# A change to a kernel

A Trainium2 kernel in raw Bass. Each change is traced through the code before it is run; then its result is given, and at the end why.

## The inputs

From the reference program:

~~~python
D_MODEL = 1024
BATCH = 1
SEQ = 512
DEPTH = 1
N_Q_HEADS = 16
N_KV_HEADS = 2
HEAD_DIM = 64
Q_GROUP = N_Q_HEADS // N_KV_HEADS
WINDOW = 128
BLOCK = 128
ATTN_W = N_Q_HEADS * HEAD_DIM
KV_W = N_KV_HEADS * HEAD_DIM
N_BUCKETS = 32
MAX_DISTANCE = 128
LRU_W = D_MODEL
LRU_BLOCKS = 8
LRU_BW = LRU_W // LRU_BLOCKS
CONV_W = 4
LRU_C = 8.0
N_EXPERTS = 16
N_GROUPS = 4
EXPERTS_PER_GROUP = N_EXPERTS // N_GROUPS
TOP_K = 2
EXPERT_FF = 512
ALPHA = (2 * DEPTH) ** 0.25
BETA = (8 * DEPTH) ** -0.25
LN_EPS = 1e-5
IN_SPLITS = (ATTN_W, KV_W, KV_W, LRU_W, LRU_W, D_MODEL, D_MODEL)
IN_W = sum(IN_SPLITS)
kernel_name = "hybrid_swa_rglru_grouped_moe_deepnorm_adaln"
~~~

The reference program's inputs, by name, type and shape:

~~~text
x: float32 [1, 512, 1024]
c: float32 [1, 1024]
ada_w: float32 [1, 1024, 6144]
ada_b: float32 [1, 6144]
w_in: float32 [1, 1024, 5376]
attn_sink: float32 [1, 16]
rel_bias: float32 [32, 16]
conv_w: float32 [1, 4, 1024]
conv_b: float32 [1, 1024]
lru_wa: float32 [1, 8, 128, 128]
lru_ba: float32 [1, 1024]
lru_wx: float32 [1, 8, 128, 128]
lru_bx: float32 [1, 1024]
lru_lambda: float32 [1, 1024]
w_out: float32 [1, 1024, 1024]
ln1_g: float32 [1, 1024]
ln1_b: float32 [1, 1024]
router_w: float32 [1024, 16]
router_b: float32 [16]
moe_w_gate: float32 [1, 16, 1024, 512]
moe_w_up: float32 [1, 16, 1024, 512]
moe_w_down: float32 [1, 16, 512, 1024]
ln2_g: float32 [1, 1024]
ln2_b: float32 [1, 1024]
~~~

## The kernel

This version passes the check below. Parts that the changes do not touch are left out, as marked.

~~~python
import math
from contextlib import ExitStack
import numpy as np
import concourse.bass as bass
from concourse import mybir
ALU = mybir.AluOpType
ACT = mybir.ActivationFunctionType
AX = mybir.AxisListType
F32 = mybir.dt.float32
F32R = mybir.dt.float32r
BF16 = mybir.dt.bfloat16
I32 = mybir.dt.int32
U32 = mybir.dt.uint32
P = 128
D = 1024
KT = D // P
T = 512
NT = T // P
NQ, HD = 16, 64
WIN = 128
NBUCKET, MAXDIST = 32, 128
NE, GRP, EPG = 16, 4, 4
FF = 512
FT = FF // P
ALPHA = 2 ** 0.25
EPS = 1e-5
LRU_C = 8.0
MASKED = -1e30
COL_Q, COL_K, COL_V, COL_LX = 0, 1024, 1152, 1280
COL_LG, COL_GA, COL_GB = 2304, 3328, 4352
TILES = ([("k", 0, COL_K), ("v", 0, COL_V)]
         + [("lx", i, COL_LX + P * i) for i in range(KT)]
         + [("q", i, COL_Q + P * i) for i in range(KT)]
         + [("lg", i, COL_LG + P * i) for i in range(KT)]
         + [("gb", i, COL_GB + P * i) for i in range(KT)]
         + [("ga", i, COL_GA + P * i) for i in range(KT)])
NPROJ = len(TILES)
AT = {(kind, i): s for s, (kind, i, _) in enumerate(TILES)}
NSLOT = NPROJ + 1
SPLITS = ([[s + 2] for s in range(39)] + [[41, 42], [43, 44], [45, 46], [47, 48], [49]])
OUT_ORDER = [(t, k) for t in range(2) for k in range(KT)] + [(2, 0), (3, 0), (2, 1), (3, 1)] + [(t, k) for t in (2, 3) for k in range(2, KT)]
NU = 16
START = [13 + (3 * n) // 2 for n in range(NU)]
UNIT_AT = {s: n for n, s in enumerate(START)}
NA2 = 16
A2_BUFS = 3
A2_AT = [3 + (10 * n) // NA2 for n in range(NA2)]
SUB = 32
NOVER = 31
NBLK = NE + NOVER
TCOL = NBLK + 5
NSLOTS = 3
C_ID, C_LOW, C_HOT, C_TOK, C_EXP, C_LT, C_GT, C_COLG, C_SEL, C_END = 0, 128, 256, 640, 644, 660, 676, 692, 693, 709
C_IOTA, C_ROW, C_FLIP = C_END, C_END + 64, C_END + 64 + P
FIRST, MORE, LAST, NUM = 0, NE, 2 * NE, 3 * NE
def constants():
    c = np.zeros((P, C_END + 64 + 2 * P), np.float32)
    c[:, C_ID:C_ID + P] = np.eye(P)
    c[:, C_LOW:C_LOW + P] = np.triu(np.ones((P, P)), 1)
    dist = np.arange(383) - 127
    exact = NBUCKET // 2
    d = np.maximum(dist, 0)
    df = np.maximum(d, 1).astype(np.float32)
    large = exact + (np.log(df / exact) / math.log(MAXDIST / exact) * (NBUCKET - exact)).astype(np.int32)
    bucket = np.where(d < exact, d, np.minimum(large, NBUCKET - 1))
    for j in range(383):
        if 0 <= dist[j] < WIN:
            c[bucket[j], C_HOT + j] = 1.0
        else:
            c[NBUCKET, C_HOT + j] = MASKED
    c[NBUCKET, C_HOT + 383] = MASKED
    c[:, C_TOK:C_TOK + NT] = np.arange(P)[:, None] + P * np.arange(NT)[None]
    c[:, C_EXP:C_EXP + NE] = np.arange(NE)
    i, j = np.arange(4)[:, None], np.arange(4)[None]
    c[:, C_LT:C_LT + 16] = np.where(i < j, 0.0, np.where(i > j, np.finfo(np.float32).tiny, 3e38)).ravel()
    c[:, C_SEL:C_SEL + NE] = np.arange(P)[:, None] % 32 == np.arange(NE)[None]
    c[:, C_COLG] = np.arange(P) // SUB
    c[:, C_IOTA:C_IOTA + 64] = np.arange(64)
    c[:, C_FLIP:C_FLIP + P] = np.eye(P)[::-1]
    c[:, C_ROW:C_ROW + P] = np.arange(P) % SUB
    return c
def hybrid_layer(nc, x, c, ada_w, ada_b, w_in, attn_sink, rel_bias, conv_w, conv_b, lru_wa, lru_ba,
                 lru_wx, lru_bx, lru_lambda, w_out, ln1_g, ln1_b, router_w, router_b, moe_w_gate,
                 moe_w_up, moe_w_down, ln2_g, ln2_b, consts, out):
    def dram(name, shape, dt=F32):
        return nc.dram_tensor(name, shape, dt, kind="Internal").ap()
# ... lines 87 to 91 left out
    with ctx:
        base = 16512
        top = [base]
        def region(nbytes):
            at = top[0]
            top[0] += nbytes
            assert top[0] <= 229344, top[0]
            return at
        def at(offset, name, shape, dt=F32):
            size = 4 * int(np.prod(shape[1:]))
            assert offset + size <= 229344, name
            return nc.alloc_sbuf_tensor_at(name, shape, dt, offset=offset), offset + size
        KB = 1024
        R_S = region(5 * KB + 768)
        R_A = region(16 * KB)
        R_B = region(16 * KB)
        R_W = region(36 * KB)
        R_Q = region(16 * KB)
        R_U = region(32 * KB)
        R_Y = region(16 * KB)
        R_Z = region(32 * KB)
        R_T = region(38 * KB)
        def small(name, shape, dt=F32):
            t, end = at(small.at, name, shape, dt)
            small.at = (end + 31) // 32 * 32
            assert small.at <= R_A
            return t
        small.at = R_S
        cst = small("cst", [P, C_END])
        ident = cst[:, C_ID:C_ID + P]
        ones = small("ones", [P, P])
        pcol = small("pcol", [P, 64])
        k8 = small("k8", [P, KT])
# ... lines 125 to 215 left out
        def route(name, shape, dt=F32):
            t, route.at = at(route.at, name, shape, dt)
            route.at = (route.at + 31) // 32 * 32
            return t
        route.at = R_A
        rw = small("rw_sb", [P, KT, 32])
        rbr = small("rbr_sb", [1, NE])
        lg_ = route("lg_", [P, NT, NE])
        sc = route("sc", [P, NT, NE])
        cge = route("cge", [P, 256])
        cgt = route("cgt", [P, 256])
        rank = route("rank", [P, NT * GRP, EPG])
        sel = route("sel", [P, NT * GRP, EPG])
        gsc = route("gsc", [P, NT, GRP])
        grank = route("grank", [P, NT, GRP])
        mm = route("mm", [P, NT, NE], BF16)
        low_b = route("low_b", [P, P], BF16)
        ones_b = route("ones_b", [P, P], BF16)
        r2 = route("r2", [P, 2, NT, NE])
        t128 = route("t128", [P, 2, NT, NE])
        cntq = route("cntq", [P, NE])
        ovc = route("ovc", [P, NE])
        ovi = route("ovi", [P, NE])
        ovs = route("ovs", [P, NE])
        ctrlf = route("ctrlf", [P, NUM + 1])
        wr = route("wr", [P, 2, NT])
        wsum = route("wsum", [P, NT])
        pr = route("pr", [P, 2, NT])
        fr = route("fr", [P, 2, NT])
        wb = route("wb", [P, 2, NT])
        yrf = route("yrf", [P, 2, NT])
        red = route("red", [P, 2, NT])
        prq = route("prq", [P, 2, NT])
        iota = route("iota", [P, 64 + P])
        at_pos = route("at_pos", [P, 2, NT, P], F32R)
        at_blk = route("at_blk", [P, 2, NT, TCOL], F32R)
        at_w = route("at_w", [P, 2, NT, TCOL])
        wtok = route("wtok", [P, 2, NT])
        assert route.at <= R_A + 16 * KB, route.at - R_A
        wgu, wdn = [], []
        for i, homes in enumerate(((R_Q, R_U + 16 * KB, R_Y), (R_Z, R_Z + 16 * KB, R_T), (R_B, R_W, R_W + 16 * KB))):
            wgu.append([at(homes[m], f"w{'gu'[m]}{i}", [P, KT, FF])[0] for m in range(2)])
            wdn.append(at(homes[2], f"wd{i}", [P, FT, D])[0])
        assert R_Z + 32 * KB == R_T and R_B + 16 * KB == R_W
        wg_first = wgu[0][0]
        wgu[0][0] = at(R_A, "wg0_later", [P, KT, FF])[0]
        o = R_T + 16 * KB
        xring = []
        for i in range(2):
            t_, o = at(o, f"xring{i}", [P, 256])
            xring.append(t_)
        xs, o = at(o, "xs", [P, KT, SUB])
        hsil, o = at(o, "hsil", [P, 256])
        h_sb, o = at(o, "h_sb", [P, FF // 4])
        hT, o = at(o, "hT", [P, FT, SUB])
        ysb = [at(R_W + 32 * KB + KB * i, f"ysb{i}", [P, 256])[0] for i in range(4)]
        gate2c, o = at(o, "gate2c", [P, 256])
        wcol, o = at(o, "wcol", [P, 64])
        g1r, o = at(o, "g1r", [P, D])
        b1r, o = at(o, "b1r", [P, D])
        idx, o = at(o, "idx", [P, TCOL], U32)
        o = (o + 31) // 32 * 32
        ctrl, o = at(o, "ctrl", [P, NUM + 1], I32)
        assert o <= R_T + 38 * KB
        g2r, _ = at(R_Q, "g2r", [P, D])
        be2r, _ = at(R_Q + 4 * KB, "be2r", [P, D])
        fsum = small("fsum", [P, NT, 3])
        fin = [[at(home + 4 * KB * i, f"fin{i}{j}", [P, D])[0] for j, home in enumerate((R_A, R_U + 16 * KB, R_Y))]
               for i in range(NT)]
        psum = ctx.enter_context(nc.psum_tensor("psum", [P, 8, 512], F32))
        bank = [psum[:, i, :] for i in range(8)]
        scores = psum[:, 2:4, :].rearrange("p a (b s) -> p a b s", b=2)
        ptps = psum[:, 4:6, :].rearrange("p a (b h q) -> p a b h q", b=2, h=2)
        XB = (1, 2, 3, 5)
        def sem(name):
            return ctx.enter_context(nc.semaphore(name))
        id_in, const_in, param_in, adab_in, small_in = (sem(n) for n in ("id_in", "const_in", "param_in", "adab_in", "small_in"))
        x_in = [sem(f"x_in{c}") for c in range(2)]
        ada1_sem = [sem(f"ada1_in{j}") for j in range(8)]
        ada2_sem = [sem(f"ada2_in{j}") for j in range(A2_BUFS)]
        raw_in = [sem(f"raw_in{i}") for i in range(3)]
        gu_in = [[sem(f"gu_in{i}_{half}") for half in range(2)] for i in range(NSLOTS)]
        dn_in = [sem(f"dn_in{i}") for i in range(NSLOTS)]
        gath = [sem(f"gath{i}") for i in range(2)]
# ... lines 300 to 309 left out
        names = """setup_done pcol_ps bvec_ps xT_ps u_even u_odd mod1_ps mod1_sb u_hi u_lo split_hi split_lo proj_ps evac
            pcol_sb exp_small dve_order c_done bvec_sb conv_done lr_ps li_ps er_done ti_done
            ix_done ta_done m2_done sqrt_done h_done sc_ps mod1_row logit_done exp_done pt_ps pt_sb o_ps pn_done
            ya_done sq_done g_arg g_tanh gelu_done yb_done y_done y_hi y_lo ada2_used
            mod2_raw mod2_row wout_ps wo_used ln_sqrt_in ln_sqrt x1_done u2_done u2T_ps u2T_sb part_ps part_sb logits_ps
            rt_exp_in rt_exp m_done pos_ps ctrl_done pool_went pe_went y_zero z_done idx_ready onehots idx_ps slotw wcol_ps
            fin_z fin_s fin_sqrt xs_rdy gu_ps silu_done h_done_m
            hT_sb d_ps y_ev fin_n fin_out v_ps v_sb idn_done pool_in t_done a2_done route_done exp_table x1_sum x1_mean""".split()
        S = {n: sem(n) for n in names}
# ... lines 319 to 325 left out
        y_v = y_d.rearrange("r (g n) -> g r n", g=4)
        def load_gate_up(sp, e, slot, half):
            ks = slice(4 * half, 4 * half + 4)
            for m, v in enumerate((wg_v, wu_v)):
                sp.dma_start(wgu[slot][m][:, ks, :], v[e][:, ks, :]).then_inc(gu_in[slot][half], 16)
        def load_down(sp, e, slot):
            for half in range(2):
                sp.dma_start(wdn[slot][:, 2 * half:2 * half + 2, :], wd_v[e][:, half, :, :]).then_inc(dn_in[slot], 16)
        @block.sync
        def _(sp):
# ... lines 336 to 338 left out
            def load_x(q):
                sp.dma_start(x_sb[:, :, 512 * q:512 * q + 512], x_v[:, :, 512 * q:512 * q + 512]).then_inc(x_in[q], 16)
            def load_tile(t):
                if t >= 3:
                    sp.wait_ge(S["split_lo"], t - 2)
                if t < NPROJ:
                    col = TILES[t][2]
                    sp.dma_start(raw[t % 3][:, :].rearrange("p (k n) -> p k n", k=KT),
                                 w_in_v[:, :, col:col + P]).then_inc(raw_in[t % 3], 16)
                else:
                    k = t - NPROJ
                    sp.dma_start(raw[t % 3][:, :], w_out[0, k * P:(k + 1) * P, :]).then_inc(raw_in[t % 3], 16)
# ... lines 351 to 358 left out
            def load_bias(hg):
                if hg >= 2:
                    sp.wait_ge(S["logit_done"], 4 * (hg - 1))
                for par in range(2):
                    src = bass.AP(bias_vec_d.tensor, (4 * hg + par) * 384, [[1, P], [2 * 384, 2], [1, 256]])
                    sp.dma_start(bias[hg % 2][:, par, :, :], src).then_inc(bias_in[hg % 2], 16)
# ... lines 365 to 385 left out
            def row_of(i):
                return mod_flat[i * D:(i + 1) * D].partition_broadcast(P)
            sp.wait_ge(S["proj_ps"], NPROJ - 2)
            sp.dma_start(gate1r[:, :], row_of(0)).then_inc(rows_in, 16)
# ... lines 390 to 396 left out
            for half in range(2):
                ks = slice(4 * half, 4 * half + 4)
                sp.dma_start(wg_first[:, ks, :], wg_v[0][:, ks, :]).then_inc(gu_in[0][half], 16)
                sp.dma_start(wgu[0][1][:, ks, :], wu_v[0][:, ks, :]).then_inc(gu_in[0][half], 16)
            load_down(sp, 0, 0)
            def piece(e, slot, m, half):
                ks = slice(4 * half, 4 * half + 4)
                sp.dma_start(wgu[slot][m][:, ks, :], (wg_v, wu_v)[m][e][:, ks, :]).then_inc(gu_in[slot][half], 16)
            for m in range(2):
                for half in range(2):
                    sp.wait_ge(S["wo_used"], 2 * m + half + 1)
                    piece(1, 1, m, half)
            for half in range(2):
                sp.wait_ge(S["wo_used"], 5 + half)
                sp.dma_start(wdn[1][:, 2 * half:2 * half + 2, :], wd_v[1][:, half, :, :]).then_inc(dn_in[1], 16)
            sp.wait_ge(S["wo_used"], KT)
            sp.dma_start(iota[:, :], consts[:, C_IOTA:C_IOTA + 64 + P]).then_inc(iota_in, 16)
            for g in range(4):
                sp.dma_start(gate2c[32 * g:32 * g + 32, :],
                             mod_flat[2 * D + 256 * g:2 * D + 256 * g + 256].partition_broadcast(32)).then_inc(ln1_in, 16)
            for half in range(2):
                piece(2, 2, 0, half)
            sp.wait_ge(S["part_ps"], 3)
            sp.wait_ge(S["fin_n"], NT)
            for t in range(2):
                sp.wait_ge(u2_st[t], 16)
            for half in range(2):
                piece(2, 2, 1, half)
            sp.wait_ge(S["u2_done"], NT)
            sp.wait_ge(u2_st[2], 16)
            load_down(sp, 2, 2)
            sp.wait_ge(S["logits_ps"], NT)
            sp.dma_start(g1r[:, :], ln1_g[0].partition_broadcast(P)).then_inc(ln1_in, 16)
            sp.dma_start(b1r[:, :], ln1_b[0].partition_broadcast(P)).then_inc(ln1_in, 16)
            sp.wait_ge(S["ctrl_done"], 1)
            sp.wait_ge(S["wcol_ps"], 1)
            sp.wait_ge(S["route_done"], 1)
            for half in range(2):
                piece(3, 0, 0, half)
            def last_block(i):
                return sp.value_load(ctrl[0:1, i], min_val=0, max_val=NBLK - 1)
            def refill(e, slot, last):
                sp.wait_ge(S["gu_ps"], last + 1)
                for half in range(2):
                    if slot > 0:
                        piece(e, slot, 0, half)
                    piece(e, slot, 1, half)
                sp.wait_ge(S["d_ps"], last + 1)
                load_down(sp, e, slot)
            with sp.Fori(1, 5) as trip:
                for slot in range(NSLOTS):
                    refill(3 * trip + slot, slot, last_block(bass.ds(3 * trip + (LAST + slot - 3), 1)))
                last = last_block(bass.ds(3 * trip + LAST, 1))
                sp.wait_ge(S["gu_ps"], last + 1)
                for half in range(2):
                    piece(3 * trip + 3, 0, 0, half)
            refill(15, 0, last_block(slice(LAST + 12, LAST + 13)))
            sp.dma_start(g2r[:, :], ln2_g[0].partition_broadcast(P)).then_inc(rows_in, 16)
            sp.dma_start(be2r[:, :], ln2_b[0].partition_broadcast(P)).then_inc(rows_in, 16)
            for t in range(NT):
                sp.wait_ge(S["fin_out"], t + 1)
                sp.dma_start(out[0, t * P:(t + 1) * P, :], fin[t][0][:, :]).then_inc(out_st, 16)
            sp.wait_ge(out_st, 16 * NT)
        @block.gpsimd
        def _(pool):
            pool.dma_start(rbs[0:NBUCKET, :], rel_bias).then_inc(S["pool_in"], 16)
            pool.dma_start(sinkt[:, :], attn_sink[0].partition_broadcast(P)).then_inc(S["pool_in"], 16)
            pool.wait_ge(S["u_lo"], 1)
            pool.dma_start(flip[:, :], consts[:, C_FLIP:C_FLIP + P]).then_inc(flip_in, 16)
            pool.wait_ge(S["proj_ps"], 1)
            for n in range(NA2):
                j, half = n // 2, n % 2
                if n == A2_BUFS:
                    for h in range(2):
                        for g in range(4):
                            lo_ = 2 * D + (4 * h + g) * 512
                            gg = (g + 2 * h) % 4
                            pool.dma_start(adab2[32 * gg:32 * gg + 32, h, :],
# ... lines 475 to 496 left out
            def gather(par):
                pool.indirect_dma_start(xring[par][:, :], None, u2_g,
                                        bass.IndirectOffsetOnAxis(ap=idn[par][:, 0:1], axis=0)).then_inc(gath[par], 16)
            for par in range(2):
                pool.tensor_copy(idn[par][:, :], idx[:, par:par + 1]).then_inc(S["idn_done"], 1)
                pool.wait_ge(S["idn_done"], par + 1)
                gather(par)
            pool.wait_ge(S["ctrl_done"], 1)
            nblk = pool.value_load(ctrl[0:1, NUM:NUM + 1], min_val=NE, max_val=NBLK)
            with pool.Fori(0, nblk, 4) as b:
                for j in range(4):
                    pool.wait_ge(S["xs_rdy"], b + (j + 1))
                    pool.sem_inc(S["pool_went"], 1)
                    pool.tensor_copy(idn[j % 2][:, :], idx[:, bass.ds(b + (j + 2), 1)]).then_inc(S["idn_done"], 1)
                    pool.wait_ge(S["idn_done"], b + (j + 3))
                    pool.sem_inc(S["pool_went"], 1)
# ... lines 513 to 527 left out
        def _(act):
            A = act.activation
            act.dma_start(ccol[:, :], c[0].rearrange("(p j) -> p j", j=8)).then_inc(small_in, 16)
            act.dma_start(cst[:, C_ID:C_ID + P], consts[:, C_ID:C_ID + P]).then_inc(id_in, 16)
            act.wait_ge(S["setup_done"], 6)
            for g in range(4):
                act.dma_start(adab1[32 * g:32 * g + 1, :], ada_b[0, g * 512:(g + 1) * 512].rearrange("(a n) -> a n", a=1))\
                    .then_inc(adab_in, 16)
            for j, (a, b) in enumerate(((conv_w[0].rearrange("j (k p) -> (j k) p", p=P), 32),
# ... lines 537 to 541 left out
                act.dma_start(prm[r:r + b, :], a).then_inc(param_in, 16)
            act.dma_start(cst[:, P:C_END], consts[:, P:C_END]).then_inc(const_in, 16)
            act.wait_ge(small_in, 16)
            A(tiny[:, 0, :], ccol[:, :], ACT.Exp, scale=-1.0).then_inc(S["exp_small"], 1)
            act.wait_ge(S["pcol_ps"], 1)
            A(pcol[:, :], bank[7][:, 0:64], ACT.Copy).then_inc(S["pcol_sb"], 1)
            act.wait_ge(S["dve_order"], 4)
            A(tiny[:, 1, :], tiny[:, 1, :], ACT.Exp).then_inc(S["exp_small"], 1)
            act.wait_ge(S["bvec_ps"], 1)
# ... lines 551 to 580 left out
            def evacuate(s):
# ... lines 582 to 599 left out
                elif kind == "gb":
                    act.wait_ge(S["gelu_done"], min(KT, KT - 1 + i))
                    if i >= 2:
                        act.wait_ge(S["yb_done"], i - 1)
                    A(gt[i % 2][:, :], b, ACT.Tanh, scale=0.5).then_inc(S["evac"], 1)
                else:
                    act.wait_ge(S["yb_done"], min(KT, KT - 1 + i))
                    if i >= 2:
                        act.wait_ge(S["y_done"], i - 1)
# ... lines 609 to 681 left out
            def ln_sqrt(t):
                act.wait_ge(S["ln_sqrt_in"], t + 1)
                A(rstd[:, t:t + 1], aggr[:, t, 1:2], ACT.Sqrt, bias=epst[:, 0:1]).then_inc(S["ln_sqrt"], 1)
            def store_u2(t):
                act.wait_ge(S["u2_done"], t + 1)
                act.dma_start(u2_d[t * P:(t + 1) * P, :], u2[t][:, :]).then_inc(u2_st[t], 16)
            def u2_columns(t):
                if t >= 2:
                    act.wait_ge(S["part_ps"], t - 1)
                for half in range(2):
                    act.wait_ge(S["u2T_ps"], 2 * t + half + 1)
                    A(u2T[t % 2][:, 4 * half:4 * half + 4, :], bank[4 + half].rearrange("p (k n) -> p k n", k=4), ACT.Copy)\
                        .then_inc(S["u2T_sb"], 1)
            def logit_parts(t):
                act.wait_ge(S["part_ps"], t + 1)
                if t >= 1:
                    act.wait_ge(S["logits_ps"], t)
                A(lgT[:, :], bank[6][:, 128:256], ACT.Copy).then_inc(S["part_sb"], 1)
# ... lines 700 to 727 left out
            def gated(b):
                act.wait_ge(S["gu_ps"], b + 1)
                A(hsil[64:128, :], psum[0:64, 0, 0:256], ACT.Silu).then_inc(S["silu_done"], 1)
            def y_store(b, q):
                act.wait_ge(S["y_ev"], b + 2)
                for g in range(4):
                    act.dma_start(y_v[g, bass.ds(b * SUB, SUB), :], ysb[q][32 * g:32 * g + 32, :]).then_inc(y_st[q], 16)
            for b in range(4):
                gated(b)
                if b >= 1:
                    y_store(b - 1, b - 1)
            act.wait_ge(S["ctrl_done"], 1)
            nblk = act.value_load(ctrl[0:1, NUM:NUM + 1], min_val=NE, max_val=NBLK)
            with act.Fori(4, nblk, 4) as b:
# ... lines 742 to 746 left out
            def moments(t):
                z, spare = fin[t][0][:, :], fin[t][1][:, :]
                act.wait_ge(S["fin_z"], t + 1)
                A(fsum[:, t, 1:2], fsum[:, t, 0:1], ACT.Copy, scale=-1.0 / D).then_inc(S["fin_s"], 1)
                act.wait_ge(S["fin_s"], 2 * t + 1)
                A(spare, z, ACT.Square, bias=fsum[:, t, 1:2], accum_out=fsum[:, t, 2:3]).then_inc(S["fin_s"], 1)
                act.wait_ge(S["fin_s"], 2 * t + 2)
                A(rstd[:, t:t + 1], fsum[:, t, 2:3], ACT.Sqrt, bias=epst[:, 0:1], scale=1.0 / D).then_inc(S["fin_sqrt"], 1)
# ... lines 755 to 759 left out
        def _(dve):
            V = nc.vector
            n_order = [0]
            def mark(ins):
                n_order[0] += 1
                ins.then_inc(S["dve_order"], 1)
                return n_order[0]
            def chain(ins):
                dve.wait_ge(S["dve_order"], mark(ins))
            V.memset(ones[:, :], 1.0).then_inc(S["setup_done"], 1)
            V.memset(adab1[:, :], 0.0).then_inc(S["setup_done"], 1)
            V.memset(rbs[NBUCKET:NBUCKET + 1, :], 1.0).then_inc(S["setup_done"], 1)
# ... lines 772 to 783 left out
            def split(t):
                dve.wait_ge(S["split_hi"], t + 1)
                if t < NPROJ:
                    r3 = raw[t % 3][:, :].rearrange("p (k n) -> p k n", k=KT)
                    V.tensor_tensor(wlo[t % 3][:, :, :], r3, whi[t % 3][:, :, :].bitcast(F32), ALU.subtract)\
                        .then_inc(S["split_lo"], 1)
                else:
                    k = t - NPROJ
                    V.tensor_tensor(wol[k][:, :], raw[t % 3][:, :], woh[k][:, :].bitcast(F32), ALU.subtract)\
                        .then_inc(S["split_lo"], 1)
# ... lines 794 to 802 left out
            def u_low(k):
                dve.wait_ge(S["u_hi"], k + 1)
                if k % 2 == 0:
                    dve.wait_ge(S["u_even"], k // 2 + 1)
                else:
                    dve.wait_ge(S["u_odd"], k // 2 + 1)
                V.tensor_tensor(ul[:, k, :], uT[:, k, :], uh[:, k, :].bitcast(F32), ALU.subtract).then_inc(S["u_lo"], 1)
            for k in range(0, KT, 2):
                dve.wait_ge(S["xT_ps"], k + 2)
# ... lines 812 to 836 left out
            for s in range(NPROJ + 2):
# ... lines 838 to 862 left out
                if n is not None:
# ... lines 864 to 870 left out
                    for a in range(2):
                        k_ = mark(V.tensor_tensor(ssb[n % 2][:, a, :, 0:hi], scores[:, a, :, 0:hi],
                                                  bias[hg % 2][:, a, :, 0:hi], ALU.add))
                    dve.wait_ge(S["dve_order"], k_)
                    chain(V.tensor_reduce(mx[:, r, :].rearrange("p (a b) -> p a b", a=2), sl, AX.X, ALU.max))
                    chain(V.scalar_tensor_tensor(negm[:, r, :], mx[:, r, :], -1.0, nsink[:, 4 * hg:4 * hg + 4],
# ... lines 877 to 948 left out
            for t in range(NT):
# ... lines 950 to 959 left out
                if t < NT - 1:
                    chain(V.scalar_tensor_tensor(z, z, ALPHA, zt[:, :], ALU.mult, ALU.add))
                    for a in range(2):
                        k_ = mark(V.bn_stats(stats[:, a, :], x1[:, t, a * 512:(a + 1) * 512]))
                    dve.wait_ge(S["dve_order"], k_)
                    V.bn_aggr(aggr[:, t, :], stats[:, :, :].rearrange("p a b -> p (a b)")).then_inc(S["ln_sqrt_in"], 1)
                    dve.wait_ge(S["ln_sqrt_in"], t + 1)
                    chain(V.scalar_tensor_tensor(zt[:, :], z, aggr[:, t, 0:1], a2r[:, :], ALU.subtract, ALU.mult))
                else:
                    V.tensor_tensor_reduce(z, z, zt[:, :], 1.0, 0.0, ALU.add, ALU.add, fsum[:, t, 0:1]).then_inc(S["x1_sum"], 1)
# ... lines 970 to 974 left out
            dve.wait_ge(S["wo_used"], KT)
            mark(V.tensor_copy(low_b[:, :], cst[:, C_LOW:C_LOW + P]))
            mark(V.tensor_copy(ones_b[:, :], ones[:, :]))
            dve.wait_ge(S["logits_ps"], NT)
            lgp = bank[6][:, 0:64].rearrange("p (t e) -> p t e", t=NT)
            b3 = [P, NT, NE]
            chain(V.tensor_reduce(red[:, 0, :], lgp, AX.X, ALU.max))
            V.tensor_tensor(lg_[:, :, :], lgp, red[:, 0, :].unsqueeze(2).to_broadcast(b3), ALU.subtract)\
                .then_inc(S["rt_exp_in"], 1)
            dve.wait_ge(S["rt_exp"], 1)
            chain(V.tensor_reduce(red[:, 1, :], sc[:, :, :], AX.X, ALU.add))
            chain(V.reciprocal(red[:, 1, :], red[:, 1, :]))
            chain(V.tensor_tensor(sc[:, :, :], sc[:, :, :], red[:, 1, :].unsqueeze(2).to_broadcast(b3), ALU.mult))
            def ranks(out3, in3, n):
                i_of = in3.unsqueeze(3).to_broadcast([P, n, 4, 4])
                j_of = in3.unsqueeze(2).to_broadcast([P, n, 4, 4])
                ge = cge[:, 0:16 * n].rearrange("p (g i j) -> p g i j", i=4, j=4)
                flat = cge[:, 0:16 * n].rearrange("p (g m) -> p g m", m=16)
                chain(V.tensor_tensor(ge, i_of, j_of, ALU.subtract))
                chain(V.tensor_tensor(flat, flat, cst[:, C_LT:C_LT + 16].unsqueeze(1).to_broadcast([P, n, 16]), ALU.is_ge))
                chain(V.tensor_reduce(out3, cge[:, 0:16 * n].rearrange("p (g i j) -> p g j i", i=4, j=4), AX.X, ALU.add))
            sc3 = sc[:, :, :].rearrange("p t (g e) -> p (t g) e", g=GRP)
            ranks(rank[:, :, :], sc3, 16)
            chain(V.scalar_tensor_tensor(sel[:, :, :], rank[:, :, :], 2.0, sc3, ALU.is_lt, ALU.mult))
            chain(V.tensor_reduce(gsc[:, :, :].rearrange("p t g -> p (t g)"), sel[:, :, :], AX.X, ALU.add))
            ranks(grank[:, :, :], gsc[:, :, :], 4)
            chain(V.tensor_scalar(grank[:, :, :], grank[:, :, :], 0.0, None, ALU.is_equal))
            gb_ = grank[:, :, :].rearrange("p t g -> p (t g)").unsqueeze(2).to_broadcast([P, 16, 4])
            for r in range(2):
                v = r2[:, r, :, :].rearrange("p t (g e) -> p (t g) e", g=GRP)
                k_ = mark(V.scalar_tensor_tensor(v, rank[:, :, :], float(r), gb_, ALU.is_equal, ALU.mult))
            dve.wait_ge(S["dve_order"], k_)
            V.tensor_tensor(mm[:, :, :], r2[:, 0, :, :], r2[:, 1, :, :], ALU.add).then_inc(S["m_done"], 1)
            two = [P, 2, NT, NE]
            def of_choice(out_, v4):
                chain(V.tensor_tensor(t128[:, :, :, :], r2[:, :, :, :], v4, ALU.mult))
                return mark(V.tensor_reduce(out_, t128[:, :, :, :], AX.X, ALU.add))
            k_ = of_choice(wr[:, :, :], sc[:, :, :].unsqueeze(1).to_broadcast(two))
            dve.wait_ge(S["dve_order"], k_)
            chain(V.tensor_tensor(wsum[:, :], wr[:, 0, :], wr[:, 1, :], ALU.add))
            chain(V.reciprocal(wsum[:, :], wsum[:, :]))
            dve.wait_ge(S["pos_ps"], 1)
            pos = bank[7][:, 0:64].rearrange("p (t e) -> p t e", t=NT)
            mark(V.tensor_scalar(cntq[:, :], bank[7][:, 64:80], 1.0 / SUB, None, ALU.mult))
            chain(V.tensor_tensor(t128[:, :, :, :], r2[:, :, :, :], pos.unsqueeze(1).to_broadcast(two), ALU.mult))
            dve.wait_ge(iota_in, 16)
            over = cge[:, 0:15 * NE].rearrange("p (e m) -> p e m", m=15)
            steps = iota[:, 1:16].unsqueeze(1)
            k_ovc = mark(V.tensor_tensor(over, cntq[:, :].unsqueeze(2).to_broadcast([P, NE, 15]),
                                         steps.to_broadcast([P, NE, 15]), ALU.is_gt))
            k_pr = mark(V.tensor_reduce(pr[:, :, :], t128[:, :, :, :], AX.X, ALU.add))
            dve.wait_ge(S["dve_order"], k_ovc)
            k_ovc = mark(V.tensor_reduce(ovc[:, :], over, AX.X, ALU.add))
            dve.wait_ge(S["dve_order"], k_pr)
            k_wb = mark(V.tensor_scalar(prq[:, :, :], pr[:, :, :], 1.0 / SUB, None, ALU.mult))
            dve.wait_ge(S["dve_order"], k_ovc)
            k_ovi = mark(V.tensor_tensor_scan(ovi[:, :], ones[:, 0:NE], ovc[:, :], 0.0, ALU.mult, ALU.add))
            dve.wait_ge(S["dve_order"], k_wb)
            within = cgt[:, 0:15 * 2 * NT].rearrange("p (m j) -> p m j", j=15)
            k_wb = mark(V.tensor_tensor(within, prq[:, :, :].rearrange("p r t -> p (r t)").unsqueeze(2).to_broadcast([P, 2 * NT, 15]),
                                        steps.to_broadcast([P, 2 * NT, 15]), ALU.is_ge))
            dve.wait_ge(S["dve_order"], k_ovi)
            k_ovs = mark(V.tensor_tensor(ovs[:, :], ovi[:, :], ovc[:, :], ALU.subtract))
            dve.wait_ge(S["dve_order"], k_wb)
            k_wb = mark(V.tensor_reduce(wb[:, :, :].rearrange("p r t -> p (r t)"), within, AX.X, ALU.add))
            dve.wait_ge(S["dve_order"], k_ovs)
            ebc = cst[:, C_EXP:C_EXP + NE]
            first = ctrlf[:, FIRST:FIRST + NE]
            k_first = mark(V.tensor_tensor(first, ovs[:, :], ebc, ALU.add))
            dve.wait_ge(S["dve_order"], k_wb)
            k_pr = mark(V.scalar_tensor_tensor(pr[:, :, :], wb[:, :, :], -float(SUB), pr[:, :, :], ALU.mult, ALU.add))
            dve.wait_ge(S["dve_order"], k_first)
            k_fr = of_choice(fr[:, :, :], first.unsqueeze(1).unsqueeze(1).to_broadcast(two))
            dve.wait_ge(S["dve_order"], k_fr)
            chain(V.tensor_tensor(fr[:, :, :], fr[:, :, :], wb[:, :, :], ALU.add))
            for t in range(NT):
                for r in range(2):
                    mark(V.tensor_scalar(at_pos[:, r, t, :], iota[:, 64:64 + P], pr[:, r, t:t + 1], None, ALU.is_equal))
                    V.tensor_scalar(at_blk[:, r, t, :], iota[:, 0:TCOL], fr[:, r, t:t + 1], cst[:, C_TOK + t:C_TOK + t + 1],
                                    ALU.is_equal, ALU.mult).then_inc(S["onehots"], 1)
            mark(V.tensor_tensor(wtok[:, :, :], wr[:, :, :], wsum[:, :].unsqueeze(1).to_broadcast([P, 2, NT]), ALU.mult))
            mark(V.tensor_copy(ctrlf[:, MORE:MORE + NE], ovc[:, :]))
            mark(V.tensor_tensor(ctrlf[:, LAST:LAST + NE], ovi[:, :], ebc, ALU.add))
            chain(V.tensor_scalar(ctrlf[:, NUM:NUM + 1], ovi[:, NE - 1:NE], float(NE), None, ALU.add))
            V.tensor_copy(ctrl[:, :], ctrlf[:, :]).then_inc(S["ctrl_done"], 1)
            dve.wait_ge(S["idx_ps"], 1)
            V.tensor_scalar(idx[:, :], bank[7][:, 128:128 + TCOL], 4.0, cst[:, C_COLG:C_COLG + 1], ALU.mult, ALU.add)\
                .then_inc(S["idx_ready"], 1)
            for t in range(NT):
                for r in range(2):
                    V.tensor_scalar(at_w[:, r, t, :], iota[:, 0:TCOL], fr[:, r, t:t + 1], wtok[:, r, t:t + 1],
                                    ALU.is_equal, ALU.mult).then_inc(S["slotw"], 1)
            chain(V.tensor_scalar(yrf[:, :, :], fr[:, :, :], float(SUB), None, ALU.mult))
            chain(V.tensor_tensor(yrf[:, :, :], yrf[:, :, :], pr[:, :, :], ALU.add))
            V.tensor_copy(yrow[:, :, :], yrf[:, :, :]).then_inc(S["route_done"], 1)
            dve.wait_ge(S["route_done"], 1)
            dve.wait_ge(S["wcol_ps"], 1)
            chain(V.tensor_copy(wcol[:, 0:TCOL], bank[7][:, 256:256 + TCOL]))
            def x_columns(n, landed):
                dve.wait_ge(gath[n], landed)
                V.transpose(xs[:, :, :].rearrange("p k i -> p (k i)"),
                            xring[n][:, :].rearrange("i (p k) -> i k p", k=KT)).then_inc(S["xs_rdy"], 1)
            def next_x_columns(b, par, landed):
                dve.wait_ge(S["gu_ps"], b + 1)
                x_columns(par, landed)
            def gate_times_up(b, again=True):
                dve.wait_ge(S["silu_done"], b + 1)
                if again:
                    dve.wait_ge(S["hT_sb"], b)
                for a in range(2):
                    V.tensor_tensor(h_sb[64 * a:64 * a + 64, :], psum[64:128, 0, P * a:P * a + P],
                                    hsil[64:128, P * a:P * a + P], ALU.mult).then_inc(S["h_done_m"], 1)
            def h_columns(b, again=True):
                dve.wait_ge(S["h_done_m"], b * 2 + 2)
                if again:
                    dve.wait_ge(S["d_ps"], b)
                V.transpose(hT[:, :, :].rearrange("p k i -> p (k i)"), h_sb[:, :].rearrange("i (p k) -> i k p", k=FT))\
                    .then_inc(S["hT_sb"], 1)
            def settle(t):
                z = x1[:, t, :]
                if t < NT - 1:
                    chain(V.scalar_tensor_tensor(z, z, aggr[:, t, 0:1], g1r[:, :], ALU.subtract, ALU.mult))
                else:
                    chain(V.scalar_tensor_tensor(z, z, fsum[:, t, 1:2], g1r[:, :], ALU.add, ALU.mult))
                V.scalar_tensor_tensor(z, z, rstd[:, t:t + 1], b1r[:, :], ALU.mult, ALU.add).then_inc(S["x1_done"], 1)
            x_columns(0, 16)
            dve.wait_ge(ln1_in, 16 * 6)
            mark(V.tensor_scalar(rstd[:, :], rstd[:, :], ALPHA, None, ALU.mult))
            chain(V.tensor_scalar(b1r[:, :], b1r[:, :], ALPHA, None, ALU.mult))
            def y_weighted(b, q, stored):
                dve.wait_ge(S["d_ps"], b + 1)
                dve.wait_ge(y_st[q], stored)
                V.scalar_tensor_tensor(ysb[q][:, :], bank[3][:, 0:256], wcol[:, bass.ds(b, 1)], gate2c[:, :],
                                       ALU.mult, ALU.mult).then_inc(S["y_ev"], 1)
            settle(0)
# ... lines 1110 to 1113 left out
            for b in range(1, NT):
# ... lines 1115 to 1118 left out
                if b + 1 < NT:
                    settle(b + 1)
            nblk = dve.value_load(ctrl[0:1, NUM:NUM + 1], min_val=NE, max_val=NBLK)
            last = dve.value_load(ctrl[0:1, LAST + NE - 1:LAST + NE], min_val=NE - 1, max_val=NBLK - 1)
            with dve.Fori(NT, nblk, 4) as b:
                for j in range(4):
# ... lines 1125 to 1135 left out
            def residual(t):
                z, ya_, yb_ = fin[t]
                dve.wait_ge(fgather[t], 32)
                if t <= 1:
                    chain(V.tensor_tensor(x1[:, t, :], x1[:, t, :], ya_[:, :], ALU.add))
                V.tensor_tensor_reduce(z[:, :], x1[:, t, :], yb_[:, :], 1.0, 0.0, ALU.add, ALU.add, fsum[:, t, 0:1])\
                    .then_inc(S["fin_z"], 1)
            def normalise(t):
                z, ya_, yb_ = fin[t]
                dve.wait_ge(S["fin_sqrt"], t + 1)
                chain(V.reciprocal(rstd[:, t:t + 1], rstd[:, t:t + 1]))
                chain(V.scalar_tensor_tensor(z[:, :], z[:, :], fsum[:, t, 1:2], g2r[:, :], ALU.add, ALU.mult))
                V.scalar_tensor_tensor(z[:, :], z[:, :], rstd[:, t:t + 1], be2r[:, :], ALU.mult, ALU.add)\
                    .then_inc(S["fin_out"], 1)
# ... lines 1150 to 1155 left out
        def _(pe):
            mmul = nc.tensor.matmul
            def modulate(j, weights, out_, done, turn=0):
                for g in range(4):
                    r = 32 * ((g + turn) % 4)
                    ins = mmul(out_[r:r + 32, :], cact[:, j:j + 1].to_broadcast([P, 32]),
                               weights[:, g * 512:(g + 1) * 512], start=(j == 0), stop=(j == 7))
                ins.then_inc(done, 1)
# ... lines 1164 to 1282 left out
            def to_router(t):
                pe.wait_ge(S["u2_done"], t + 1)
                for half in range(2):
                    if t >= 1:
                        pe.wait_ge(S["u2T_sb"], 2 * t - 1 + half)
                    for k in range(4 * half, 4 * half + 4):
                        ins = nc.tensor.transpose(psum[:, 4 + half, (k % 4) * P:(k % 4 + 1) * P],
                                                  u2[t][:, k * P:(k + 1) * P], ident)
                    ins.then_inc(S["u2T_ps"], 1)
            def logit_parts(t):
                if t == 0:
                    pe.wait_ge(late_in, 16 * 14)
                if t >= 1:
                    pe.wait_ge(S["part_sb"], t)
                for half in range(2):
                    pe.wait_ge(S["u2T_sb"], 2 * t + half + 1)
                    for g in range(4):
                        ins = mmul(psum[32 * g:32 * g + 32, 6, 128:256], rw[:, 4 * half + g, :], u2T[t % 2][:, 4 * half + g, :],
                                   start=(half == 0), stop=(half == 1), skip_group_check=True)
                ins.then_inc(S["part_ps"], 1)
            def logits(t):
                pe.wait_ge(S["part_sb"], t + 1)
                o_ = bank[6][:, t * NE:(t + 1) * NE]
                mmul(o_, ones[0:1, :], rbr[:, :], start=True, stop=False, skip_group_check=True)
                mmul(o_, lgT[:, :], cst[:, C_SEL:C_SEL + NE], start=False, stop=True, skip_group_check=True)\
                    .then_inc(S["logits_ps"], 1)
            def out_product(t, n, k):
                o_ = bank[2 * (t % 2) + n]
                a, b = yh[:, k, t * P:(t + 1) * P], yl[:, k, t * P:(t + 1) * P]
                cols = slice(n * 512, (n + 1) * 512)
                mmul(o_, a, woh[k][:, cols], start=(k == 0), stop=False)
                mmul(o_, a, wol[k][:, cols], start=False, stop=False)
                return mmul(o_, b, woh[k][:, cols], start=False, stop=(k == KT - 1))
# ... lines 1316 to 1355 left out
            def slot_weights():
                for t in range(NT):
                    for r in range(2):
                        pe.wait_ge(S["slotw"], 2 * t + r + 1)
                        ins = mmul(bank[7][:, 256:256 + TCOL], at_pos[:, r, t, :].bitcast(F32), at_w[:, r, t, :],
                                   start=(t == 0 and r == 0), stop=(t == NT - 1 and r == 1), skip_group_check=True)
                ins.then_inc(S["wcol_ps"], 1)
            slot_weights()
            def warm():
                pe.wait_ge(gu_in[0][0], 32)
                for k in range(2):
                    mmul(bank[4], ident, wg_first[:, k, :], start=True, stop=True)
            warm()
            def gate_up(b, slot, landed=None, first=False, again=True):
                gate = wg_first if first else wgu[slot][0]
                if not first or again:
# ... lines 1372 to 1374 left out
                for k in range(KT):
                    if landed is not None and k % 4 == 0:
                        pe.wait_ge(gu_in[slot][k // 4], landed)
                    for g in range(4):
                        w = (gate, wgu[slot][1])[g // 2][:, k, :].rearrange("p (a b m) -> p b a m", a=2, b=2)
                        ins = mmul(psum[32 * g:32 * g + 32, 0, 0:256].rearrange("p (a m) -> p a m", a=2), xs[:, k, :], w[:, g % 2],
                                   start=(k == 0), stop=(k == KT - 1))
                ins.then_inc(S["gu_ps"], 1)
            def down(b, slot, landed):
                pe.wait_ge(S["hT_sb"], b + 1)
                pe.wait_ge(S["y_ev"], b + 1)
                pe.wait_ge(dn_in[slot], landed)
                for k in range(FT):
                    for g in range(4):
                        ins = mmul(psum[32 * g:32 * g + 32, 3, 0:256], hT[:, k, :],
                                   wdn[slot][:, k, g * 256:(g + 1) * 256], start=(k == 0), stop=(k == FT - 1))
                ins.then_inc(S["d_ps"], 1)
            def more_blocks(first, more, slot, landed, of_first=False):
                with pe.If(more > 0):
                    with pe.Fori(0, more) as j:
                        b = first + 1 + j
                        gate_up(b, slot, first=of_first)
                        down(b - 1, slot, landed)
            gate_up(0, 0, 32, first=True, again=False)
            pe.wait_ge(S["ctrl_done"], 1)
            more = pe.value_load(ctrl[0:1, MORE:MORE + 1], min_val=0, max_val=NOVER)
            more_blocks(0, more, 0, 32, of_first=True)
# ... lines 1402 to 1414 left out
_INS = ["x", "c", "ada_w", "ada_b", "w_in", "attn_sink", "rel_bias", "conv_w", "conv_b", "lru_wa", "lru_ba",
        "lru_wx", "lru_bx", "lru_lambda", "w_out", "ln1_g", "ln1_b", "router_w", "router_b", "moe_w_gate",
        "moe_w_up", "moe_w_down", "ln2_g", "ln2_b"]
def kernel(**inputs):
# ... lines 1419 to 1422 left out
    for name in _INS + ["consts"]:
        a = constants() if name == "consts" else np.ascontiguousarray(inputs[name])
        arrays[f"in_{name}_dram"] = a
        args.append(nc.dram_tensor(f"in_{name}_dram", a.shape, mybir.dt.from_np(a.dtype), kind="ExternalInput").ap())
    out = nc.dram_tensor("out_0_dram", (1, T, D), F32, kind="ExternalOutput").ap()
# ... lines 1428 to 1431 left out
~~~

## The check

Each version is built for the chip and then run in the instruction-level simulator with its race detector on. The run must end, and the outputs must be finite and agree with the reference within bounds. A version can fail by a data race, a semaphore race, a deadlock, NaN or inf, wrong values, a read of memory that it has not written, or a refusal by the build. The simulator fills memory that was never written with NaN and refuses most reads of bytes that still belong to an earlier tile.

## Change 1, to the kernel above

~~~diff
--- before.py
+++ after.py
@@ -52,7 +52,9 @@
 NSLOTS = 3
 C_ID, C_LOW, C_HOT, C_TOK, C_EXP, C_LT, C_GT, C_COLG, C_SEL, C_END = 0, 128, 256, 640, 644, 660, 676, 692, 693, 709
 C_IOTA, C_ROW, C_FLIP = C_END, C_END + 64, C_END + 64 + P
-FIRST, MORE, LAST, NUM = 0, NE, 2 * NE, 3 * NE
+FIRST, MORE, LAST, NUM, ORDER = 0, NE, 2 * NE, 3 * NE, 3 * NE + 1
+NCTRL = ORDER + NE
+NFREE = NE - 3
 def constants():
     c = np.zeros((P, C_END + 64 + 2 * P), np.float32)
     c[:, C_ID:C_ID + P] = np.eye(P)
@@ -235,9 +237,9 @@
         t128 = route("t128", [P, 2, NT, NE])
         cntq = route("cntq", [P, NE])
         ovc = route("ovc", [P, NE])
-        ovi = route("ovi", [P, NE])
-        ovs = route("ovs", [P, NE])
-        ctrlf = route("ctrlf", [P, NUM + 1])
+        key, smaller, down2, ends, pos_e, blocks, first_e = [route(n, [P, NE]) for n in
+                                                             ("key", "smaller", "down2", "ends", "pos_e", "blocks", "first_e")]
+        ctrlf = route("ctrlf", [P, NCTRL])
         wr = route("wr", [P, 2, NT])
         wsum = route("wsum", [P, NT])
         pr = route("pr", [P, 2, NT])
@@ -275,7 +277,7 @@
         b1r, o = at(o, "b1r", [P, D])
         idx, o = at(o, "idx", [P, TCOL], U32)
         o = (o + 31) // 32 * 32
-        ctrl, o = at(o, "ctrl", [P, NUM + 1], I32)
+        ctrl, o = at(o, "ctrl", [P, NCTRL], I32)
         assert o <= R_T + 38 * KB
         g2r, _ = at(R_Q, "g2r", [P, D])
         be2r, _ = at(R_Q + 4 * KB, "be2r", [P, D])
@@ -431,8 +433,11 @@
             sp.wait_ge(S["ctrl_done"], 1)
             sp.wait_ge(S["wcol_ps"], 1)
             sp.wait_ge(S["route_done"], 1)
+            def expert_at(i):
+                return sp.value_load(ctrl[0:1, i], min_val=3, max_val=NE - 1)
+            e = expert_at(slice(ORDER + 3, ORDER + 4))
             for half in range(2):
-                piece(3, 0, 0, half)
+                piece(e, 0, 0, half)
             def last_block(i):
                 return sp.value_load(ctrl[0:1, i], min_val=0, max_val=NBLK - 1)
             def refill(e, slot, last):
@@ -445,12 +450,15 @@
                 load_down(sp, e, slot)
             with sp.Fori(1, 5) as trip:
                 for slot in range(NSLOTS):
-                    refill(3 * trip + slot, slot, last_block(bass.ds(3 * trip + (LAST + slot - 3), 1)))
+                    e = expert_at(bass.ds(3 * trip + (ORDER + slot), 1))
+                    refill(e, slot, last_block(bass.ds(3 * trip + (LAST + slot - 3), 1)))
+                e = expert_at(bass.ds(3 * trip + (ORDER + 3), 1))
                 last = last_block(bass.ds(3 * trip + LAST, 1))
                 sp.wait_ge(S["gu_ps"], last + 1)
                 for half in range(2):
-                    piece(3 * trip + 3, 0, 0, half)
-            refill(15, 0, last_block(slice(LAST + 12, LAST + 13)))
+                    piece(e, 0, 0, half)
+            e = expert_at(slice(ORDER + NE - 1, ORDER + NE))
+            refill(e, 0, last_block(slice(LAST + 12, LAST + 13)))
             sp.dma_start(g2r[:, :], ln2_g[0].partition_broadcast(P)).then_inc(rows_in, 16)
             sp.dma_start(be2r[:, :], ln2_b[0].partition_broadcast(P)).then_inc(rows_in, 16)
             for t in range(NT):
@@ -1027,24 +1035,40 @@
             k_ovc = mark(V.tensor_reduce(ovc[:, :], over, AX.X, ALU.add))
             dve.wait_ge(S["dve_order"], k_pr)
             k_wb = mark(V.tensor_scalar(prq[:, :, :], pr[:, :, :], 1.0 / SUB, None, ALU.mult))
+            ebc = cst[:, C_EXP:C_EXP + NE]
+            free = slice(3, NE)
             dve.wait_ge(S["dve_order"], k_ovc)
-            k_ovi = mark(V.tensor_tensor_scan(ovi[:, :], ones[:, 0:NE], ovc[:, :], 0.0, ALU.mult, ALU.add))
+            k_key = mark(V.scalar_tensor_tensor(key[:, :], ovc[:, :], float(NE), ebc, ALU.mult, ALU.add))
+            mark(V.tensor_scalar(blocks[:, :], ovc[:, :], 1.0, None, ALU.add))
+            mark(V.tensor_copy(pos_e[:, 0:3], ebc[:, 0:3]))
             dve.wait_ge(S["dve_order"], k_wb)
             within = cgt[:, 0:15 * 2 * NT].rearrange("p (m j) -> p m j", j=15)
             k_wb = mark(V.tensor_tensor(within, prq[:, :, :].rearrange("p r t -> p (r t)").unsqueeze(2).to_broadcast([P, 2 * NT, 15]),
                                         steps.to_broadcast([P, 2 * NT, 15]), ALU.is_ge))
-            dve.wait_ge(S["dve_order"], k_ovi)
-            k_ovs = mark(V.tensor_tensor(ovs[:, :], ovi[:, :], ovc[:, :], ALU.subtract))
+            dve.wait_ge(S["dve_order"], k_key)
+            among = [P, NFREE, NFREE]
+            over_f = cge[:, 0:NFREE * NFREE].rearrange("p (e f) -> p e f", f=NFREE)
+            k_s = mark(V.tensor_tensor(over_f, key[:, free].unsqueeze(2).to_broadcast(among),
+                                       key[:, free].unsqueeze(1).to_broadcast(among), ALU.is_gt))
             dve.wait_ge(S["dve_order"], k_wb)
             k_wb = mark(V.tensor_reduce(wb[:, :, :].rearrange("p r t -> p (r t)"), within, AX.X, ALU.add))
-            dve.wait_ge(S["dve_order"], k_ovs)
-            ebc = cst[:, C_EXP:C_EXP + NE]
-            first = ctrlf[:, FIRST:FIRST + NE]
-            k_first = mark(V.tensor_tensor(first, ovs[:, :], ebc, ALU.add))
+            dve.wait_ge(S["dve_order"], k_s)
+            k_s = mark(V.tensor_reduce(smaller[:, free], over_f, AX.X, ALU.add))
             dve.wait_ge(S["dve_order"], k_wb)
             k_pr = mark(V.scalar_tensor_tensor(pr[:, :, :], wb[:, :, :], -float(SUB), pr[:, :, :], ALU.mult, ALU.add))
-            dve.wait_ge(S["dve_order"], k_first)
-            k_fr = of_choice(fr[:, :, :], first.unsqueeze(1).unsqueeze(1).to_broadcast(two))
+            dve.wait_ge(S["dve_order"], k_s)
+            k_d = mark(V.tensor_scalar(down2[:, free], smaller[:, free], -2.0, float(2 * NFREE - 1), ALU.mult, ALU.add))
+            mark(V.tensor_scalar(ends[:, free], smaller[:, free], 0.0, float(NFREE), ALU.is_equal, ALU.mult))
+            dve.wait_ge(S["dve_order"], k_d)
+            chain(V.scalar_tensor_tensor(down2[:, free], smaller[:, free], 2.0, down2[:, free], ALU.mult, ALU.min))
+            chain(V.scalar_tensor_tensor(pos_e[:, free], down2[:, free], 2.0, ends[:, free], ALU.add, ALU.add))
+            square = [P, NE, NE]
+            earlier = cge[:, 0:NE * NE].rearrange("p (e f) -> p e f", f=NE)
+            chain(V.tensor_tensor(earlier, pos_e[:, :].unsqueeze(2).to_broadcast(square),
+                                  pos_e[:, :].unsqueeze(1).to_broadcast(square), ALU.is_gt))
+            chain(V.tensor_tensor(earlier, earlier, blocks[:, :].unsqueeze(1).to_broadcast(square), ALU.mult))
+            chain(V.tensor_reduce(first_e[:, :], earlier, AX.X, ALU.add))
+            k_fr = of_choice(fr[:, :, :], first_e[:, :].unsqueeze(1).unsqueeze(1).to_broadcast(two))
             dve.wait_ge(S["dve_order"], k_fr)
             chain(V.tensor_tensor(fr[:, :, :], fr[:, :, :], wb[:, :, :], ALU.add))
             for t in range(NT):
@@ -1053,10 +1077,6 @@
                     V.tensor_scalar(at_blk[:, r, t, :], iota[:, 0:TCOL], fr[:, r, t:t + 1], cst[:, C_TOK + t:C_TOK + t + 1],
                                     ALU.is_equal, ALU.mult).then_inc(S["onehots"], 1)
             mark(V.tensor_tensor(wtok[:, :, :], wr[:, :, :], wsum[:, :].unsqueeze(1).to_broadcast([P, 2, NT]), ALU.mult))
-            mark(V.tensor_copy(ctrlf[:, MORE:MORE + NE], ovc[:, :]))
-            mark(V.tensor_tensor(ctrlf[:, LAST:LAST + NE], ovi[:, :], ebc, ALU.add))
-            chain(V.tensor_scalar(ctrlf[:, NUM:NUM + 1], ovi[:, NE - 1:NE], float(NE), None, ALU.add))
-            V.tensor_copy(ctrl[:, :], ctrlf[:, :]).then_inc(S["ctrl_done"], 1)
             dve.wait_ge(S["idx_ps"], 1)
             V.tensor_scalar(idx[:, :], bank[7][:, 128:128 + TCOL], 4.0, cst[:, C_COLG:C_COLG + 1], ALU.mult, ALU.add)\
                 .then_inc(S["idx_ready"], 1)
@@ -1067,6 +1087,16 @@
             chain(V.tensor_scalar(yrf[:, :, :], fr[:, :, :], float(SUB), None, ALU.mult))
             chain(V.tensor_tensor(yrf[:, :, :], yrf[:, :, :], pr[:, :, :], ALU.add))
             V.tensor_copy(yrow[:, :, :], yrf[:, :, :]).then_inc(S["route_done"], 1)
+            at_place = cge[:, 0:NE * NE].rearrange("p (q e) -> p q e", e=NE)
+            picked = cgt[:, 0:NE * NE].rearrange("p (q e) -> p q e", e=NE)
+            chain(V.tensor_tensor(at_place, pos_e[:, :].unsqueeze(1).to_broadcast(square),
+                                  ebc.unsqueeze(2).to_broadcast(square), ALU.is_equal))
+            for col, of_expert in ((ORDER, ebc), (MORE, ovc[:, :]), (FIRST, first_e[:, :])):
+                chain(V.tensor_tensor(picked, at_place, of_expert.unsqueeze(1).to_broadcast(square), ALU.mult))
+                chain(V.tensor_reduce(ctrlf[:, col:col + NE], picked, AX.X, ALU.add))
+            chain(V.tensor_tensor(ctrlf[:, LAST:LAST + NE], ctrlf[:, FIRST:FIRST + NE], ctrlf[:, MORE:MORE + NE], ALU.add))
+            chain(V.tensor_scalar(ctrlf[:, NUM:NUM + 1], ctrlf[:, LAST + NE - 1:LAST + NE], 1.0, None, ALU.add))
+            V.tensor_copy(ctrl[:, :], ctrlf[:, :]).then_inc(S["ctrl_done"], 1)
             dve.wait_ge(S["route_done"], 1)
             dve.wait_ge(S["wcol_ps"], 1)
             chain(V.tensor_copy(wcol[:, 0:TCOL], bank[7][:, 256:256 + TCOL]))
~~~

### Trace

1. The hunks, in order.
 - Constants: `ORDER = 49`, `NCTRL = 65`, `NFREE = 13`.
 - Route tiles: `ovi` and `ovs` go; `key, smaller, down2, ends, pos_e, blocks, first_e` come, 64 bytes each; `ctrlf` grows from 49 to 65 columns.
 - `ctrl` grows to 65 columns in R_T.
 - SP: expert numbers come from `ctrl[ORDER + place]` instead of the trip count.
 - DVE: scan and subtract are replaced by key, rank, position and `first_e`, using `cge`.
 - DVE: the four-instruction `ctrlf`/`ctrl` block after `wtok` is removed.
 - DVE: a new block after `yrow` fills `ctrlf` through `cge` and `cgt`, and increments `ctrl_done` there.

2. Does R_A still hold the route tiles? Running total in bytes: `lg_`, `sc` 512; `cge`, `cgt` 2560; `rank`, `sel`, `gsc`, `grank` 3200; `mm` 3456 (counted at 4 bytes an element); `low_b`, `ones_b` 4480; `r2`, `t128` 5504; `cntq`, `ovc` 5632; seven new 6080; `ctrlf` 260, rounded to 288, 6368; `wr`, `wsum` 6432; six of 32 6624; `iota` 7392; `at_pos` 11488; `at_blk` and `at_w` (TCOL = 52, 1664 each) 14816; `wtok` 14848. The limit is 16384, so it fits. `ctrl` ends near R_T + 31460 against 38912. What else lies in those extra 64 bytes of R_T is in lines left out.

3. Are the positions a permutation? With s = `smaller` from 0 to 12, `down2 = min(2s, 25 - 2s)`, and `pos_e = down2 + 2 + ends`. s=0 gives 0+2+13 = 15; s=1 gives 4; s=6 gives 14; s=7 gives 11+2 = 13; s=8 gives 11; s=12 gives 3. Together these are 3..15, each once. Keys `16*ovc + e` are distinct small integers, so the ranks have no ties. Experts 0..2 keep places 0..2, which matches the static loads.

4. Do the block tables agree? `first_e[e]` sums `ovc + 1` over experts with smaller `pos_e`. `LAST = FIRST + MORE` by place, and `NUM = LAST[15] + 1` is the total. The copied columns are FIRST 0..15, MORE 16..31, LAST 32..47, NUM 48 and ORDER 49..64; all 65 are written before `V.tensor_copy(ctrl[:, :], ctrlf[:, :])`. No unwritten read arises.

5. SP loop. Trip 1, slot 0 reads ORDER+3 and LAST+0; slot 2 reads ORDER+5 and LAST+2; the tail reads ORDER+6 and LAST+3. Trip 3 starts at ORDER+9 and LAST+6. Trip 4 tail reads ORDER+15 = 64 and LAST+12, in bounds. Values stay within 3..15, so `min_val=3` holds. The final refill takes ORDER+15, whose gate half trip 4 loaded.

6. Does SP overwrite R_A too early? `wg0_later` lies over the route tiles. SP waits for `ctrl_done`, now raised by the last route instruction, whose inputs come through `chain`; `wcol_ps` covers PE's reads of `at_pos` and `at_w`. That closes it.

7. Can the later `ctrl_done` deadlock? Its DVE block needs `idx_ps` before it. PE's printed wait for `ctrl_done` follows `slot_weights()` and `gate_up(0, ...)`. ACT's and Pool's printed waits follow work needing no `ctrl` value from DVE beyond that block. DVE then raises `xs_rdy` after it. No cycle appears; lines 1316 to 1355 of PE are left out.

8. Waits in the position code. `key` waits on the second `k_ovc`, so `over` in `cge` is consumed before `over_f` overwrites it. `blocks` and `pos_e[:, 0:3]` have lower marks than `k_d`, so that wait covers them. `ends` is marked after `k_d`, but the next `chain` on `down2` waits on a higher count before `pos_e` reads `ends`. `earlier` overwrites `cge` after the wait on `k_s`. `pr` is covered by `k_d`. All closed.

9. Waits that went with the removed block. Before the change, `mark(V.tensor_tensor(wtok...))` was followed by two marks and `chain(V.tensor_scalar(ctrlf[:, NUM:NUM + 1], ...))`. That `chain` waited until `dve_order` reached its own number, three above that of `wtok`. It was thus also the wait for `wtok`, though it names only `ctrlf`.

10. What stands between `wtok` and its reader now? The sequence is `mark(wtok)`, `dve.wait_ge(S["idx_ps"], 1)`, the `idx` instruction, then `V.tensor_scalar(at_w[:, r, t, :], ..., fr[:, r, t:t + 1], wtok[:, r, t:t + 1], ...)`. The first trip, t=0, r=0, reads `wtok[:, 0, 0:1]` as a pointer scalar; t=1, r=1 and t=3, r=1 read their columns likewise. The next wait on `dve_order` is the `chain` on `yrf`, after all eight readers.

11. Does `idx_ps` order it indirectly? DVE's supply to that PE product is `onehots`, whose eighth increment is on the last `at_blk`, issued before `wtok`. `wtok` increments only `dve_order`, so `idx_ps` can rise while the `wtok` write is outstanding. PE's exact wait is in lines left out, but `onehots` cannot signal `wtok`.

12. Does the queue itself order the pair? The Trainium skill's VectorE page states that the drain does not make a same-engine read-after-write safe, and gives a `[P,1]` operand read stale as its measured case. It also reports that one intervening DVE op removed the stale read on silicon, and the `idx` instruction intervenes here. That is an observed timing effect, with no semaphore edge behind it. The same page says the vendor's compiler treats a same-engine read-after-write as needing a semaphore. Every other dependent pair in this stretch has such a wait.

13. The remaining new code: `at_place`, `picked`, the reductions and `ctrlf` all go through `chain`. `fr` was chained before `at_w`. DVE's later `value_load` of `ctrl` follows PE progress made after `ctrl_done`, through `d_ps`. Nothing more is open.

14. Weighing: arithmetic, space, SP indices and reuse of R_A hold. The one fault is the unordered write of `wtok` against its reads in the `at_w` loop, present in the instruction stream on every schedule. The values may well come out right, so the race detector is expected to report it first, as a data race in SBUF on the vector engine.

Verdict before the run: it fails with a data race (chance of passing: 8 in 100).

### Result

The version failed with a data race.

~~~text
RaceCondition: Single-core race (core 0)
READ(wtok_188) without proper synchronization with prior op WRITE(wtok_188) which is DVE instruction #500, but this READ is only synchronized with DVE instructions through #499.
Prior Instruction I-2844 : DVE TensorTensor out=[dt.float32@wtok_188_set:[[8, 128], [1, 8]]] in=[dt.float32@wr_176_set:[[8, 128], [1, 8]], dt.float32@wsum_177_set:[[4, 128], [0, 2], [1, 4]]] op=AluOpType.mult  update:S[dve_order]++1
Current Instruction I-2847 : DVE TensorScalarPtr out=[dt.float32@at_w_187_set:[[416, 128], [1, 52]]] in=[dt.float32@iota_184_set:[[192, 128], [1, 52]], dt.float32@fr_179_set:[[8, 128], [1, 1]], dt.float32@wtok_188_set:[[8, 128], [1, 1]]] op0=AluOpType.is_equal reverse0=False op1=AluOpType.mult reverse1=False apply_transpose=False is_tensor_scalar_addr=False is_scalar_tensor_tensor=False is_tensor_tensor_scan=False negate_second_output=False  update:S[slotw]++1
~~~

## Trying a fix

Steps 9 to 11 found this fault. The message's prior I-2844 is the `wtok` product, DVE instruction #500, raising `dve_order`; its reader I-2847 fills `at_w`, raises `slotw` and is synchronized only through #499. The repair must order the pair before the loop; making `mark` a `chain` does it.

~~~diff
--- before.py
+++ after.py
@@ -1077,5 +1077,5 @@
                     V.tensor_scalar(at_blk[:, r, t, :], iota[:, 0:TCOL], fr[:, r, t:t + 1], cst[:, C_TOK + t:C_TOK + t + 1],
                                     ALU.is_equal, ALU.mult).then_inc(S["onehots"], 1)
-            mark(V.tensor_tensor(wtok[:, :, :], wr[:, :, :], wsum[:, :].unsqueeze(1).to_broadcast([P, 2, NT]), ALU.mult))
+            chain(V.tensor_tensor(wtok[:, :, :], wr[:, :, :], wsum[:, :].unsqueeze(1).to_broadcast([P, 2, NT]), ALU.mult))
             dve.wait_ge(S["idx_ps"], 1)
             V.tensor_scalar(idx[:, :], bank[7][:, 128:128 + TCOL], 4.0, cst[:, C_COLG:C_COLG + 1], ALU.mult, ALU.add)\
~~~

The wait on `dve_order` now stands between the `wtok` write and all eight `at_w` readers, with no increment or mark number changed. It waits only for DVE's own earlier work, so it adds no cycle. The later `ctrl` copy has a `chain` on `wcol` behind it before the `value_load` reads. What remains is a hidden second fault, in the runtime expert loads, the block tables or left-out PE lines; the printed arithmetic makes that unlikely. Chance of passing: 88 in 100.

The patched version passed the check.

The pass confirms that step 9's lost wait was the fault the check met. The `chain` cures it, since `wtok` is complete before any `at_w` reader issues. It also orders somewhat more than the pair needs: DVE now waits for `wtok` before the `idx_ps` wait and the `idx` instruction, which do not read it. A wait just before the `at_w` loop would leave those free. The patched version was not run on a chip.

## Why change 1 failed

The deciding rule is the check's: a read needs synchronization with the prior write even on the same engine, and `mark` raises `dve_order` without waiting. The Trainium skill's VectorE page agrees that the drain does not make such a read safe. Before the change, the `chain` on `ctrlf[:, NUM:NUM + 1]` protected these lines. That page also measured that one intervening DVE op removed the staleness, and `idx` intervenes, so harm on a chip is unclear.

The trace in hindsight. Steps 9 to 11 decided it and hold in what they conclude. One detail of step 9 is false: the removed `chain` does not name only `ctrlf`, since it also reads `ovi[:, NE - 1:NE]`. The point stands, because it does not name `wtok`. The sums to 14848 and 31460 bytes, the positions 3 to 15, and the SP indices up to ORDER+15 recount correctly.

Step 7 rests partly on left-out PE lines, step 11 on PE's unseen wait, and step 13 on left-out DVE lines around `d_ps`. For DVE's own `value_load` of `ctrl`, the printed `chain` on `wcol`, issued after the `ctrl` copy, already gives the order. The simulator pass of the patched version settles, for the check, the doubts on deadlock, space and `ctrl` ordering. Step 12's question about silicon stays open.

To carry over. When a block that holds a `chain` is moved or removed, list every earlier instruction its wait also covered, and find for each later access that conflicts with it (a read of what it wrote, or a write over what it read or wrote) a wait that still reaches it, on the same engine too.
